# A change to a kernel

A Trainium2 kernel in raw Bass. Each change is traced through the code before it is run; then its result is given, and at the end why.

## The inputs

From the reference program:

~~~python
D_MODEL = 1024
BATCH = 1
SEQ = 512
DEPTH = 1
CHUNK = 128
SGU_HEADS = 8
SGU_HEAD_DIM = D_MODEL // SGU_HEADS
SGU_WIDTH = SGU_HEADS * SGU_HEAD_DIM
POOL_WINDOWS = (2, 4, 8, 16)
POOL_GROUPS = len(POOL_WINDOWS)
POOL_WIDTH = D_MODEL
POOL_GROUP_DIM = POOL_WIDTH // POOL_GROUPS
N_BRANCHES = 2
SPLIT_SGU = 2 * SGU_WIDTH
SPLIT_POOL = SPLIT_SGU + POOL_WIDTH
IN_WIDTH = SPLIT_POOL + N_BRANCHES * D_MODEL
N_EXPERTS = 16
N_EXPERT_GROUPS = 4
EXPERTS_PER_GROUP = N_EXPERTS // N_EXPERT_GROUPS
TOP_K = 2
D_EXPERT = D_MODEL // 2
N_MOD = 6
EPS = 1e-6
kernel_name = 'hybrid_sgu_pool_grouped_moe_adaln'
_drawn_inputs = setup_inputs
def setup_inputs(seed: int = 0) -> dict:
    key = jax.random.key(seed)
    ks = jax.random.split(key, 24)
    f32 = jnp.float32
    nrm = lambda k, shape, s: jax.random.normal(k, shape, f32) * s
    L, D = DEPTH, D_MODEL
    return {
        'x': nrm(ks[0], (BATCH, SEQ, D), 1.0),
        'c': nrm(ks[1], (BATCH, D), 1.0),
        'w_ada': nrm(ks[2], (L, D, N_MOD * D), 0.5 * D ** -0.5),
        'b_ada': nrm(ks[3], (L, N_MOD * D), 0.02),
        'norm_mix_g': 1.0 + nrm(ks[4], (L, D), 0.02),
        'w_in': nrm(ks[5], (L, D, IN_WIDTH), D ** -0.5),
        'v_norm_g': 1.0 + nrm(ks[6], (L, SGU_WIDTH), 0.02),
        'sgu_w': nrm(ks[7], (L, SGU_HEADS, CHUNK, CHUNK), CHUNK ** -0.5),
        'sgu_b': 1.0 + nrm(ks[8], (L, SGU_HEADS, CHUNK), 0.1),
        'pool_w': nrm(ks[9], (L, POOL_GROUPS, POOL_GROUP_DIM, POOL_GROUP_DIM), POOL_GROUP_DIM ** -0.5),
        'pool_scale': 1.0 + nrm(ks[10], (L, POOL_WIDTH), 0.1),
        'w_branch_a': nrm(ks[11], (L, SGU_WIDTH, D), SGU_WIDTH ** -0.5),
        'w_branch_b': nrm(ks[12], (L, POOL_WIDTH, D), POOL_WIDTH ** -0.5),
        'w_out': nrm(ks[13], (L, D, D), D ** -0.5),
        'norm_ffn_g': 1.0 + nrm(ks[14], (L, D), 0.02),
        'router_w': nrm(ks[15], (D, N_EXPERTS), D ** -0.5),
        'router_bias': nrm(ks[16], (N_EXPERTS,), 0.01),
        'w_exp_gate': nrm(ks[17], (L, N_EXPERTS, D, D_EXPERT), D ** -0.5),
        'w_exp_up': nrm(ks[18], (L, N_EXPERTS, D, D_EXPERT), D ** -0.5),
        'w_exp_down': nrm(ks[19], (L, N_EXPERTS, D_EXPERT, D), D_EXPERT ** -0.5),
        'final_norm_g': 1.0 + nrm(ks[20], (D,), 0.02),
    }
def setup_inputs(seed=0):
    import zlib
    import numpy as np
    out = dict(_drawn_inputs(seed))
    spreads = {}
    factors = {'norm_mix_g': 6.159,
     'v_norm_g': 17.753,
     'final_norm_g': 8.116,
     'norm_ffn_g': 8.0,
     'router_bias': 4.248}
    for name, (base, spread) in spreads.items():
        noise = np.random.default_rng([zlib.crc32(name.encode()), seed]).standard_normal(out[name].shape)
        drawn = base * np.exp(spread * noise) if base else spread * noise
        out[name] = jnp.asarray(drawn.astype(out[name].dtype))
    for name, factor in factors.items():
        out[name] = (out[name] * factor).astype(out[name].dtype)
    return out
~~~

## The kernel

This version passes the check below. Parts that the changes do not touch are left out, as marked.

~~~python
from contextlib import ExitStack
import concourse.bass as bass
from concourse import mybir
F32 = mybir.dt.float32
F32R = mybir.dt.float32r
I32 = mybir.dt.int32
ALU = mybir.AluOpType
ACT = mybir.ActivationFunctionType
AX_X = mybir.AxisListType.X
ds = bass.ds
P = 128
SEQ = 512
NT = SEQ // P
D = 1024
ND = D // P
NH = 8
E = 16
EG = 4
FE = D // 2
NF = FE // P
WINDOWS = (2, 4, 8, 16)
EPS = 1e-6
CH = 2048
CC = CH // ND
RING_A = 4
RING = 6
V0, U0, P0, G0, O0 = 0, 4, 8, 12, 28
M0 = 32
RAW_ADA = 8
RAW_V = RAW_ADA
RAW_G = RAW_V + G0
ADA_PLACE = (0, 1, 2, 3, 5, 6, 8, 9)
V_PLACE = (4, 7, 10, 11)
V_SPLIT = (0, 2, 1, 3)
RAW_O = RAW_G + 32
TILES_MAX = E + 8
LAST_BANK = 2
SKIP = 2048
FIN_X = (4, 5, 6, 8)
def tokens_moe_kernel(nc, A, out):
    w_ada = A["w_ada"][0].rearrange("(k p) n -> p k n", p=P)
    w_in = A["w_in"][0].rearrange("(k p) n -> p k n", p=P)
    w_a = A["w_branch_a"][0].rearrange("(k p) n -> p k n", p=P)
    w_b = A["w_branch_b"][0].rearrange("(k p) n -> p k n", p=P)
    w_out = A["w_out"][0].rearrange("(k p) n -> p k n", p=P)
    w_gate = A["w_exp_gate"][0].rearrange("e (k p) f -> e p k f", p=P)
    w_up = A["w_exp_up"][0].rearrange("e (k p) f -> e p k f", p=P)
    w_down = A["w_exp_down"][0].rearrange("e (k p) n -> e p k n", p=P)
    x_rows = A["x"][0].rearrange("(t p) d -> p t d", p=P)
    out_rows = out[0].rearrange("(t p) d -> p t d", p=P)
    hf_dram = nc.dram_tensor("hf_rows", (SEQ, D), F32, kind="Internal").ap()
    y_dram = nc.dram_tensor("expert_rows", (2 * SEQ, D), F32, kind="Internal").ap()
    hf_out = hf_dram.rearrange("(t p) d -> p t d", p=P)
    y_pairs = y_dram.rearrange("(t p two) d -> t p (two d)", p=P, two=2)
    ctx = ExitStack()
    with ctx:
        def sb(name, shape, dt=F32):
            return ctx.enter_context(nc.sbuf_tensor(name, shape, dt))
        def sem(name):
            return ctx.enter_context(nc.semaphore(name))
        ps = ctx.enter_context(nc.psum_tensor("ps", [P, 8, 512], F32))
        ident = sb("ident", [P, P])
        ones = sb("ones", [P, P])
        before = sb("before", [P, P])
# ... lines 65 to 67 left out
        with nc.sbuf_tensor("hT", [P, 2, ND, SEQ], F32R) as hT:
# ... lines 69 to 71 left out
        aT_last = hgT[:, :, 0:NF, :]
        with nc.sbuf_tensor("below_tail", [P, 3 * D], F32), nc.sbuf_tensor("tail_sel", [P, 2, SEQ], F32R) as tail_sel:
            pass
        with nc.sbuf_tensor("below_sel", [P, 3 * D], F32), nc.sbuf_tensor("sel", [P, NT, P], F32R) as sel:
            pass
        work = sb("work", [P, 5 * D])
        mx = sb("mx", [P, NT * D])
        tmp = sb("tmp", [P, 2 * D])
        iota1 = sb("iota1", [P, P])
        router = sb("router", [P, ND, E])
        cols = sb("cols", [P, 48])
        c_silu = sb("c_silu", [P, ND])
        mod_cols = sb("mod_cols", [P, 16])
        gain = sb("gain", [P, ND])
        stats = sb("stats", [P, 32])
        nrm = sb("nrm", [P, 2 * NT + 1])
        fin_rms = sb("fin_rms", [P, 1])
        eps_col = sb("eps_col", [P, 1])
        root = sb("root", [P, NT + 3])
        inv_count = sb("inv_count", [P, 16])
        bias_row = sb("bias_row", [P, E])
        order = sb("order", [P, 2, EG, EG])
        pos1 = sb("pos1", [P, NT, E])
        info = sb("info", [P, NT, E, 4], F32R)
        base = sb("base", [P, TILES_MAX])
        expert_of = sb("expert_of", [P, 32], I32)
        weights_of = sb("weights_of", [P, 2, TILES_MAX], I32)
        row_w = sb("row_w", [P, TILES_MAX])
        row_dest = sb("row_dest", [P, TILES_MAX], I32)
        tok_idx = sb("tok_idx", [P, 1], I32)
        dest_now = sb("dest_now", [P, 1], I32)
        tail_idx = sb("tail_idx", [P, 2], I32)
        tail_tok = sb("tail_tok", [P, 2])
        iota_i = sb("iota_i", [P, P], I32)
        tok_i = sb("tok_i", [P, NT], I32)
        tok_f = sb("tok_f", [P, NT])
        v = raw[:, 4:6, :].rearrange("p s c -> p (s c)")
        macc_a = raw[:, 4, :].rearrange("p (b n) -> p b n", n=512)
        xT_late = raw[:, 5, :].rearrange("p (k n) -> p k n", n=SEQ)
        macc_b = raw[:, 4:6, :].rearrange("p s c -> p (s c)")
        hf = raw[:, 4:6, :].rearrange("p s (t d) -> p (s t) d", d=D)
        shf, gff = raw[:, 0, 0:D], raw[:, 0, D:2 * D]
        ya = wsplit[:, 2:4, :, :].rearrange("p s a (b n) -> p s (a b) n", n=SEQ)
# ... lines 115 to 129 left out
        y_lo = [wsplit[:, 2 + j, 1, 0:D] for j in range(2)]
        pair = [ps[:, 0:2, :], ps[:, 4:6, :], ps[:, 6:8, :], ps[:, 2:4, :]]
        scaled = raw[:, 2:4, D:2 * D]
        rows_in = sem("rows_in")
# ... lines 134 to 139 left out
        consts, pool_step, causal, cols_t, cols_ready, c_ready = map(
            sem, ("consts", "pool_step", "causal", "cols_t", "cols_ready", "c_ready"))
        maccb_zero, rms_ready, xT_saved = map(sem, ("maccb_zero", "rms_ready", "xT_saved"))
        ws_t, ws_ready, squares, xhat_ready, xT_t, mod_mm, mod_ready, gain_ready = map(
# ... lines 144 to 153 left out
        row_mm, row_ready, o_tile, x2_half = map(sem, ("row_mm", "row_ready", "o_tile", "x2_half"))
        sq2, hf_scaled, hf_ready, hf_saved, hf_t, hfT_ready, logits_mm, expd, mask_ready, pos_mm, tiles_ready = map(
            sem, ("sq2", "hf_scaled", "hf_ready", "hf_saved", "hf_t", "hfT_ready", "logits_mm", "expd", "mask_ready",
                  "pos_mm", "tiles_ready"))
        sel_ready, idx_mm, idx_ready, gathered, hg_t, hg_hi, hg_lo = map(
# ... lines 159 to 164 left out
            sem, ("y_zero", "zero_row", "hg_zero", "tail_sel_ready", "tail_hi", "tail_lo", "tail_mm"))
        y_in = [sem(f"y_in{t}") for t in range(NT)]
        x_tiles = mx[:, :].rearrange("p (t d) -> p t d", t=NT)
        u = mx[:, :].rearrange("p (m n) -> p m n", n=SEQ)
        merged = u
        z0, win_a, win_b = (mx[:, i * (16 + SEQ):(i + 1) * (16 + SEQ)] for i in range(3))
        z = (z0, tmp[:, 0:16 + SEQ])
        pooled = mx[:, 2048:4096].rearrange("p (b k n) -> p b k n", b=2, k=2)
        sig_a = tmp[:, 0:D].rearrange("p (b n) -> p b n", b=2)
        sig_b = tmp[:, D:2 * D].rearrange("p (b n) -> p b n", b=2)
        at = [0]
        def small(n):
            at[0] += n
            return rt[:, at[0] - n:at[0]]
        te_view = lambda a: a.rearrange("p (t e) -> p t e", t=NT)
        r_d, r_p, r_sel, r_top = (small(NT * E) for _ in range(4))
        r_m_all = small((NT + 1) * E)
        r_m = r_m_all[:, 0:NT * E]
        r_d3, r_p3, r_sel3, r_m3 = map(te_view, (r_d, r_p, r_sel, r_m))
        r_4, r_4b, r_4c = (small(NT) for _ in range(3))
        r_gs, r_gr = small(NT * EG), small(NT * EG)
        r_ge, r_gt = (small(NT * E * EG).rearrange("p (g a b) -> p g a b", a=EG, b=EG) for _ in range(2))
        r_cnt, r_x, r_x2, r_x3, r_cum = (small(E) for _ in range(5))
        r_le = small(TILES_MAX * E).rearrange("p (i e) -> p i e", i=TILES_MAX)
        r_n, r_first, r_wrap, r_i = (small(TILES_MAX) for _ in range(4))
        r_extra = small(1)
        sub_ready = sem("sub_ready")
        def mix_hi(act, activation, i):
            for j in range(2):
                m = 2 * (3 - i) + j
                act.wait_ge(mix_mm, 2 * i + j + 1)
                activation(yb[:, 0, m, :], ps[:, 2 * i + j, :], ACT.Copy,
                           scale=cols[:, 24 + m:25 + m]).then_inc(yb_hi, 1)
        def mix_lo(dve, V, i):
            for j in range(2):
                m = 2 * (3 - i) + j
                dve.wait_ge(yb_hi, 2 * i + j + 1)
                V.scalar_tensor_tensor(out=yb[:, 1, m, :], in0=ps[:, 2 * i + j, :], scalar=cols[:, 24 + m:25 + m],
                                       in1=yb[:, 0, m, :].bitcast(F32), op0=ALU.mult,
                                       op1=ALU.subtract).then_inc(yb_lo, 1)
        def turned(act, activation, t):
            for half in range(2):
                act.wait_ge(hf_t, 2 * t + half + 1)
                if t >= 2:
                    act.wait_ge(logits_mm, t - 1)
                activation(hfT[:, t % 2, 4 * half:4 * half + 4, :].rearrange("p k m -> p (k m)"),
                           ps[:, 5 * (t % 2) + half, :], ACT.Copy).then_inc(hfT_ready, 1)
        block = ctx.enter_context(nc.Block())
        def split_slot(n):
            if n == M0 - 1:
                return 4
            if n < U0:
                return V_SPLIT[n]
            return n % 2 if n < M0 else (n - M0 + 2) % RING
        def raw_place(n):
            if n < U0:
                r = V_PLACE[n]
            else:
                r = RAW_V + n if n < G0 else (RAW_O + n - O0 if n >= O0 else None)
            return r % RING_A, 16 * (r // RING_A + 1)
        def wait_reg(engine, semaphore, value, least=1):
            if not isinstance(value, int):
                value = engine.to_reg(value)
            engine.wait_ge(semaphore, least)
            engine.wait_ge(semaphore, value)
        @block.sync
        def _(sp):
            def load(slot, src, k):
                sp.dma_start(raw[:, slot, :].rearrange("p (k n) -> p k n", k=k), src).then_inc(landed[slot], 16)
# ... lines 234 to 240 left out
            def load_ada(i):
                block, kh = i // 2, i % 2
                c0 = D * (1 - block % 2) + 512 * (block // 2)
                load(ADA_PLACE[i] % RING_A, w_ada[:, 4 * kh:4 * kh + 4, c0:c0 + 512], 4)
            def load_v(n):
                half, kh = n % 2, n // 2
                load(V_PLACE[n] % RING_A, w_in[:, 4 * kh:4 * kh + 4, D + half * 512:D + half * 512 + 512], 4)
# ... lines 248 to 266 left out
            for t in range(NT):
                sp.dma_start(y_pairs[t].rearrange("p (a n) -> p a n", n=D),
                             wsT.unsqueeze(1).broadcast_to([P, 2, D])).then_inc(y_zero, 16)
            sp.dma_start(wnat.rearrange("p (h j) -> p h j", h=NH),
                         A["sgu_w"][0].rearrange("h i j -> i h j")).then_inc(wnat_in, 16)
# ... lines 272 to 318 left out
            def part(i, table, chunks, source):
                new = sp.value_load(weights_of[0:1, 0, ds(table, 1)], min_val=0, max_val=1)
                again = sp.value_load(weights_of[0:1, 1, ds(table, 1)], min_val=0, max_val=1)
                with sp.If(new > 0):
                    for c in chunks:
                        wait_reg(sp, lo_ready, i * 6 + (25 + c))
                        src, k = source(c)
                        load(c, src.rearrange("a p k f -> (a p) k f"), k)
                with sp.If(again > 0):
                    for c in chunks:
                        wait_reg(sp, lo_ready, i * 6 + (25 + c))
                        sp.dma_start(signal[:, c, :], A["router_bias"]).then_inc(landed[c], 16)
# ... lines 331 to 335 left out
                part(i, i, range(4), lambda c: ((w_gate if c < 2 else w_up)[ds(e, 1), :, 4 * (c % 2):4 * (c % 2) + 4, :],
                                                4))
                part(i, i - 1, range(4, RING), lambda c: (w_down[ds(e_prev, 1), :, 2 * (c - 4):2 * (c - 4) + 2, :], 2))
            e = sp.value_load(expert_of[0:1, ds(tiles - 1, 1)], min_val=0, max_val=E - 1)
            for c in range(2):
                wait_reg(sp, lo_ready, tiles * 6 + (25 + c))
                load(c, w_down[ds(e, 1), :, 2 * c:2 * c + 2, :].rearrange("a p k f -> (a p) k f"), 2)
            sp.dma_start(gfin, A["final_norm_g"].partition_broadcast(P)).then_inc(gfin_in, 16)
            for t in (1, 3):
                sp.wait_ge(fin_ready, t // 2 + 1)
                sp.dma_start(out_rows[:, t, :], x_tiles[:, t, :]).then_inc(out_done, 16)
            sp.wait_ge(out_done, 16 * NT)
        @block.gpsimd
        def _(pool):
            g = nc.gpsimd
            g.memset(wsT, 0.0).then_inc(zero_row, 1)
            g.memset(ident[:, :], 0.0)
            g.memset(ones[:, :], 1.0)
            g.memset(before[:, :], 1.0)
            g.memset(base[:, :], 0.0)
            g.memset(eps_col[:, :], EPS)
            g.memset(order[:, :, :, :], 1.0)
            g.iota(iota_i[:, :], pattern=[[1, P]], base=1, channel_multiplier=0)
            g.iota(tok_i[:, :], pattern=[[P, NT]], base=0, channel_multiplier=1).then_inc(pool_step, 1)
            pool.wait_ge(pool_step, 1)
            g.affine_select(out=ident[:, :], in_=ident[:, :], compare_op=ALU.not_equal, fill=1.0, base=0,
                            pattern=[[-1, P]], channel_multiplier=1).then_inc(consts, 1)
            g.affine_select(out=before[:, :], in_=before[:, :], compare_op=ALU.is_gt, fill=0.0, base=0,
                            pattern=[[1, P]], channel_multiplier=-1)
            g.affine_select(out=order[:, 0, :, :], in_=order[:, 0, :, :], compare_op=ALU.is_gt, fill=0.0, base=0,
                            pattern=[[1, EG], [-1, EG]], channel_multiplier=0)
            g.affine_select(out=order[:, 1, :, :], in_=order[:, 1, :, :], compare_op=ALU.is_gt, fill=0.0, base=0,
                            pattern=[[-1, EG], [1, EG]], channel_multiplier=0)
            g.tensor_copy(iota1[:, :], iota_i[:, :])
            g.tensor_copy(tok_f[:, :], tok_i[:, :]).then_inc(consts, 1)
            pool.wait_ge(wnat_in, 16)
            w_ihj = wnat.rearrange("p (h j) -> p h j", h=NH)
            g.affine_select(out=w_ihj, in_=w_ihj, compare_op=ALU.is_ge, fill=0.0, base=0,
                            pattern=[[0, NH], [-1, P]], channel_multiplier=1).then_inc(causal, 1)
            for h in range(NH):
                pool.wait_ge(ya_hi, h + 1)
                g.tensor_tensor(ya[:, 1, h, :], u[:, h, :], ya[:, 0, h, :].bitcast(F32),
                                ALU.subtract).then_inc(ya_lo, 1)
            pool.wait_ge(mix_mm, NH)
            g.memset(macc_b, 0.0).then_inc(maccb_zero, 1)
            pool.wait_ge(maccb_zero, 1)
            pool.dma_start(macc_b[0:1, :], A["b_ada"][:, 2 * D:6 * D]).then_inc(bb_in, 16)
            def gather(j):
                wait_reg(pool, idx_ready, j + 1)
                wait_reg(pool, hg_t, j, 0)
                g.indirect_dma_start(out=hg, out_offset=None, in_=hf_dram,
                                     in_offset=bass.IndirectOffsetOnAxis(ap=tok_idx[:, 0:1], axis=0),
                                     bounds_check=SEQ - 1, oob_is_err=False).then_inc(gathered, 16)
            def scatter(j):
                wait_reg(pool, y_ready, j + 1)
                wait_reg(pool, dest_ready, j + 1)
                g.indirect_dma_start(out=y_dram, out_offset=bass.IndirectOffsetOnAxis(ap=dest_now[:, 0:1], axis=0),
                                     in_=y, in_offset=None, bounds_check=2 * SEQ - 1,
                                     oob_is_err=False).then_inc(scattered, 16)
            for c in range(2):
                pool.wait_ge(hi_ready, M0 + c + 1)
                pool.wait_ge(lo_ready, M0 + c)
                g.tensor_tensor(wsplit[:, c + 2, 1, :], raw[:, c + 2, :], wsplit[:, c + 2, 0, :].bitcast(F32),
                                ALU.subtract).then_inc(lo_ready, 1)
            pool.wait_ge(row_ready, 4)
            for t in range(NT - 1):
                pool.wait_ge(hf_scaled, t + 1)
                g.tensor_tensor(hf[:, t, :], hf[:, t, :], shf, ALU.add).then_inc(hf_ready, 1)
            pool.wait_ge(hf_saved, 16 * NT)
            pool.wait_ge(logits_mm, NT)
            g.memset(hg, 0.0).then_inc(hg_zero, 1)
            pool.wait_ge(hg_zero, 1)
            for j in range(4):
                gather(j)
            pool.wait_ge(y_zero, 16 * NT)
            scatter(0)
            pool.wait_ge(tiles_ready, 1)
            tiles = pool.value_load(expert_of[0:1, 31:32], min_val=0, max_val=7) + E
            with pool.Fori(2, tiles - 1) as i:
                gather(i + 2)
                scatter(i - 1)
            wait_reg(pool, gathered, tiles * 16 + 16)
            wait_reg(pool, scattered, tiles * 16 - 32)
            for t in range(NT):
                pool.dma_start(x_tiles[:, t, :], y_pairs[t][:, 0:D], accum_op=ALU.add).then_inc(y_in[t], 16)
            for t in range(NT):
                pool.wait_ge(y_in[t], 16)
                pool.dma_start(x_tiles[:, t, :], y_pairs[t][:, D:2 * D], accum_op=ALU.add).then_inc(y_in[t], 16)
            pool.wait_ge(gfin_in, 16)
            for t in (0, 2):
                pool.wait_ge(fin_x, FIN_X[t])
                g.tensor_tensor(scaled[:, t // 2, :], x_tiles[:, t, :], gfin, ALU.mult).then_inc(fin_gain, 1)
        @block.scalar
        def _(act):
            A_ = nc.scalar.activation
            def hi(n, slot, count, used=None):
                act.wait_ge(landed[slot], count)
                if used is not None:
                    act.wait_ge(chunk_used, used)
                A_(wsplit[:, n, 0, :], raw[:, slot, :], ACT.Copy).then_inc(hi_ready, 1)
            def square_root(col, n):
                A_(root[:, 0:n], stats[:, col:col + n], ACT.Sqrt, bias=eps_col[:, 0:1],
                   scale=1.0 / D).then_inc(rooted, 1)
            def root_table(use):
                A_(root[:, NT + use:NT + use + 1], eps_col[:, :], ACT.Sqrt)
# ... lines 441 to 458 left out
            def h_affine(k):
                act.wait_ge(gain_ready, k // 4 + 1)
                x_k = ps[:, 4 + k, :] if k < 4 else xT_late[:, k - 4, :]
                A_(x_k, x_k, ACT.Identity, scale=gain[:, k:k + 1], bias=mod_cols[:, k:k + 1]).then_inc(h_aff, 1)
            def h_high(k):
                x_k = ps[:, 4 + k, :] if k < 4 else xT_late[:, k - 4, :]
                act.wait_ge(h_aff, k + 1)
                A_(hT[:, 0, k, :], x_k, ACT.Copy).then_inc(h_hi, 1)
            def h_half(k0):
                h_affine(k0)
                for k in range(k0, k0 + 4):
                    if k < k0 + 3:
                        h_affine(k + 1)
                    h_high(k)
# ... lines 473 to 528 left out
                def hi_next(j):
                    act.wait_ge(landed[(j + 1) % 4], (q * 2 + (RAW_G // 4 + 1 + (2 if j == 3 else 0))) * 16)
                    act.wait_ge(chunk_used, q * 4 + (G0 + j))
                    A_(wsplit[:, (j + 1) % 2, 0, :], raw[:, (j + 1) % 4, :], ACT.Copy).then_inc(hi_ready, 1)
# ... lines 533 to 566 left out
            def rows_hi(j):
                act.wait_ge(hg_t, j + 1)
                A_(hgT[:, 0, :, :].rearrange("p k m -> p (k m)"), ps[:, 2:4, :].rearrange("p b n -> p (b n)"),
                   ACT.Copy).then_inc(hg_hi, 1)
            def silu(i, gate_used):
                act.wait_ge(chunk_used, gate_used)
                act.wait_ge(a_ready, i)
                A_(act_g, ps[:, 0, :], ACT.Silu).then_inc(silu_ready, 1)
            def a_hi(i):
                act.wait_ge(a_trans, i + 1)
                A_(aT[:, 0, :, :].rearrange("p k m -> p (k m)"), ps[:, 4, :], ACT.Copy).then_inc(aT_hi, 1)
            def tile(i, gate_used):
                def hi_c(c):
                    act.wait_ge(landed[c], (i + (2, 2, 3, 3, 2, 2)[c] + (13 if c < 4 else 0)) * 16)
                    act.wait_ge(chunk_used, i * 6 + (31 + c))
                    A_(wsplit[:, c, 0, :], raw[:, c, :], ACT.Copy).then_inc(hi_ready, 1)
# ... lines 583 to 598 left out
            def last_hi(c):
                act.wait_ge(landed[c], tiles * 16 + 14 * 16)
                act.wait_ge(chunk_used, tiles * 6 + (25 + c))
                A_(wsplit[:, c, 0, :], raw[:, c, :], ACT.Copy).then_inc(hi_ready, 1)
# ... lines 603 to 630 left out
        def _(dve):
            V = nc.vector
            steps = [0]
            def step(ins):
                steps[0] += 1
                ins.then_inc(chain, 1)
            def done():
                dve.wait_ge(chain, steps[0])
            def lo(n, slot):
                V.tensor_tensor(wsplit[:, n, 1, :], raw[:, slot, :], wsplit[:, n, 0, :].bitcast(F32),
                                ALU.subtract).then_inc(lo_ready, 1)
            def lo_n(n, slot):
                dve.wait_ge(hi_ready, n + 1)
                lo(split_slot(n), slot)
# ... lines 645 to 661 left out
            def root_inverse(col, n, count):
                m, half, z = stats[:, col:col + n], nrm[:, 0:n], nrm[:, NT:NT + n]
                step(V.tensor_scalar(half, m, -0.5 / D, -0.5 * EPS, ALU.mult, ALU.add))
                dve.wait_ge(rooted, count)
                step(V.reciprocal(z, root[:, 0:n]))
                done()
                step(V.tensor_tensor(m, z, z, ALU.mult))
                done()
                step(V.tensor_tensor(m, m, half, ALU.mult))
                done()
                step(V.scalar_tensor_tensor(out=m, in0=m, scalar=1.5, in1=z, op0=ALU.add, op1=ALU.mult))
                done()
            def root_inverse_1(t):
                m, half, z, q = stats[:, 24 + t:25 + t], nrm[:, 0:1], nrm[:, NT:NT + 1], nrm[:, 2 * NT:2 * NT + 1]
                step(V.tensor_scalar(half, m, -0.5 / D, -0.5 * EPS, ALU.mult, ALU.add))
                dve.wait_ge(rooted, 2 + t)
                step(V.reciprocal(z, root[:, t:t + 1]))
                done()
                step(V.scalar_tensor_tensor(out=q, in0=z, scalar=half, in1=z, op0=ALU.mult, op1=ALU.mult))
                done()
                step(V.scalar_tensor_tensor(out=m, in0=q, scalar=1.5, in1=z, op0=ALU.add, op1=ALU.mult))
                done()
            def ada(acc, slot, a):
                for k in range(ND):
                    ins = V.scalar_tensor_tensor(out=acc, in0=raw[:, slot, k * CC:(k + 1) * CC],
                                                 scalar=c_silu[:, k:k + 1], in1=acc, op0=ALU.mult, op1=ALU.add)
                    if k < ND - 1:
                        ins.then_inc(ada_step, 1)
                        dve.wait_ge(ada_step, a * (ND - 1) + (k + 1))
                    else:
                        ins.then_inc(ada_used, 1)
# ... lines 693 to 715 left out
            def modulation(h, bank):
                c = slice(4 * h, 4 * h + 4)
                c8 = slice(8 + 4 * h, 12 + 4 * h)
                dve.wait_ge(mod_mm, h + 1)
                step(V.tensor_tensor(mod_cols[:, c8], ps[:, bank, 0:4], cols[:, 40 + 4 * h:44 + 4 * h], ALU.add))
                step(V.tensor_tensor(mod_cols[:, c], ps[:, bank, 4:8], cols[:, 32 + 4 * h:36 + 4 * h], ALU.add))
                done()
                V.scalar_tensor_tensor(out=gain[:, c], in0=mod_cols[:, c8], scalar=1.0, in1=cols[:, c8],
                                       op0=ALU.add, op1=ALU.mult).then_inc(gain_ready, 1)
            def h_low(k):
                dve.wait_ge(h_hi, k + 1)
                V.tensor_tensor(hT[:, 1, k, :], ps[:, 4 + k, :] if k < 4 else xT_late[:, k - 4, :],
                                hT[:, 0, k, :].bitcast(F32), ALU.subtract).then_inc(h_lo, 1)
            dve.wait_ge(c_ready, 1)
            for i in range(4):
# ... lines 731 to 747 left out
            for n in range(V0, G0):
                if n >= U0 - 1:
                    lo_n(n + 1, (RAW_V + n + 1) % RING_A)
                if n == U0:
# ... lines 752 to 756 left out
                    for t in range(NT):
                        V.tensor_scalar(v[:, t * D:(t + 1) * D], v[:, t * D:(t + 1) * D], stats[:, 16 + t:17 + t],
                                        None, ALU.subtract).then_inc(v_centred, 1)
                    dve.wait_ge(v_square, NT)
                    inv_rms(20, NT)
                    for t in range(NT):
                        V.tensor_scalar(v[:, t * D:(t + 1) * D], v[:, t * D:(t + 1) * D], stats[:, 20 + t:21 + t],
                                        None, ALU.mult).then_inc(v_ready, 1)
                if n == P0:
                    dve.wait_ge(bsb_in, 16)
# ... lines 767 to 779 left out
                if n >= P0:
# ... lines 781 to 784 left out
                    for j in range(2):
# ... lines 786 to 801 left out
                        V.tensor_tensor(out_j[:, 0:w - 1], src[:, 16:16 + w - 1], z[j][:, 16:16 + w - 1],
                                        ALU.subtract).then_inc(pooled_ready, 1)
                        dve.wait_ge(pooled_ready, 2 * i + j + 1)
                if n > P0 + 1:
# ... lines 806 to 810 left out
            def merged_lo(k):
                dve.wait_ge(m_hi, k + 1)
                V.tensor_tensor(hT[:, 1, k, :], merged[:, k, :], hT[:, 0, k, :].bitcast(F32),
                                ALU.subtract).then_inc(m_lo, 1)
            def gate_round(q, last=False):
                def lo_next(j):
                    dve.wait_ge(hi_ready, q * 4 + (G0 + j + 2))
                    lo((j + 1) % 2, (j + 1) % 4)
                def ada_next(j):
                    dve.wait_ge(landed[j], (q * 2 + (RAW_G // 4 + 2)) * 16)
                    ada(macc_b[:, ds(q * (4 * CC) + j * CC, CC)], j, q * 4 + j)
# ... lines 822 to 870 left out
            def residual(t, half):
                b = 4 - 4 * half + t
                step(V.tensor_tensor(ps[:, b, :], ps[:, b, :], gm[:, half * 512:half * 512 + 512], ALU.mult))
                done()
                x_h = x_tiles[:, t, half * 512:half * 512 + 512]
                V.tensor_tensor(x_h, ps[:, b, :], x_h, ALU.add).then_inc(x2_half, 1)
            def normed(t):
                dve.wait_ge(sq2, t + 1)
                root_inverse_1(t)
                V.scalar_tensor_tensor(out=hf[:, t, :], in0=x_tiles[:, t, :], scalar=stats[:, 24 + t:25 + t],
                                       in1=gff, op0=ALU.mult, op1=ALU.mult).then_inc(hf_scaled, 1)
            lo_n(O0 + 3, 3)
            def mixed(t, half):
                if t < NT - 1:
                    dve.wait_ge(o_tile, 2 * t + half + 1)
                else:
                    dve.wait_ge(chunk_used, M0 - 1 + half)
                residual(t, half)
# ... lines 889 to 901 left out
            step(V.tensor_scalar(r_4c, tok_f[:, :], 2.0, float(-SKIP), ALU.mult, ALU.add))
            step(V.tensor_scalar(info[:, :, :, 0], tok_f[:, :].unsqueeze(2).broadcast_to([P, NT, E]), float(-SKIP), None,
                                 ALU.add))
            step(V.memset(r_m_all[:, NT * E:], 0.0))
            lg = ps[:, 4, 0:NT * E].rearrange("p (t e) -> p t e", t=NT)
            te = [P, NT, E]
            dve.wait_ge(logits_mm, NT)
            step(V.tensor_reduce(r_4, lg, AX_X, ALU.max))
            done()
            V.tensor_tensor(r_d3, lg, r_4.unsqueeze(2).broadcast_to(te), ALU.subtract).then_inc(sub_ready, 1)
            dve.wait_ge(expd, 1)
            step(V.tensor_reduce(r_4, r_p3, AX_X, ALU.add))
            done()
            step(V.reciprocal(r_4, r_4))
            done()
            step(V.tensor_tensor(r_p3, r_p3, r_4.unsqueeze(2).broadcast_to(te), ALU.mult))
            done()
            dve.wait_ge(bias_in, 16)
            step(V.tensor_tensor(r_sel3, r_p3, bias_row[:, :].unsqueeze(1).broadcast_to(te), ALU.add))
            done()
            def rank(values, n, result):
                pair = [P, n, EG, EG]
                mine = values.unsqueeze(3).broadcast_to(pair)
                other = values.unsqueeze(2).broadcast_to(pair)
                step(V.tensor_tensor(r_ge[:, 0:n], other, mine, ALU.is_ge))
                step(V.tensor_tensor(r_gt[:, 0:n], other, mine, ALU.is_gt))
                done()
                step(V.tensor_tensor(r_ge[:, 0:n], r_ge[:, 0:n],
                                     order[:, 0, :, :].unsqueeze(1).broadcast_to(pair), ALU.mult))
                step(V.tensor_tensor(r_gt[:, 0:n], r_gt[:, 0:n],
                                     order[:, 1, :, :].unsqueeze(1).broadcast_to(pair), ALU.mult))
                done()
                step(V.tensor_tensor(r_ge[:, 0:n], r_ge[:, 0:n], r_gt[:, 0:n], ALU.add))
                done()
                step(V.tensor_reduce(result, r_ge[:, 0:n], AX_X, ALU.add))
                done()
            ge3 = [P, NT * EG, EG]
            sel_g = r_sel.rearrange("p (g e) -> p g e", e=EG)
            top_g = r_top.rearrange("p (g e) -> p g e", e=EG)
            rank(sel_g, NT * EG, top_g)
            step(V.tensor_scalar(r_top, r_top, 2.0, None, ALU.is_lt))
            done()
            step(V.tensor_tensor(r_m, r_sel, r_top, ALU.mult))
            done()
            step(V.tensor_reduce(r_gs, r_m.rearrange("p (g e) -> p g e", e=EG), AX_X, ALU.add))
            done()
            rank(r_gs.rearrange("p (t g) -> p t g", t=NT), NT, r_gr.rearrange("p (t g) -> p t g", t=NT))
            step(V.tensor_scalar(r_gr, r_gr, 1.0, None, ALU.is_lt))
            done()
            V.tensor_tensor(r_m.rearrange("p (g e) -> p g e", e=EG), top_g,
                            r_gr.unsqueeze(2).broadcast_to(ge3), ALU.mult).then_inc(mask_ready, 1)
            dve.wait_ge(mask_ready, 1)
            step(V.tensor_tensor(r_p, r_p, r_m, ALU.mult))
            step(V.tensor_tensor(r_d3, r_m3, iota1[:, 0:E].unsqueeze(1).broadcast_to(te), ALU.mult))
            done()
            step(V.tensor_reduce(r_4, r_p3, AX_X, ALU.add))
            step(V.tensor_reduce(r_4b, r_d3, AX_X, ALU.max))
            done()
            step(V.reciprocal(r_4, r_4))
            step(V.tensor_tensor(r_d3, r_d3, r_4b.unsqueeze(2).broadcast_to(te), ALU.is_equal))
            done()
            step(V.tensor_tensor(r_p3, r_p3, r_4.unsqueeze(2).broadcast_to(te), ALU.mult))
            step(V.tensor_tensor(info[:, :, :, 3], r_d3, r_4c.unsqueeze(2).broadcast_to(te), ALU.add))
            done()
            step(V.tensor_copy(info[:, :, :, 1], r_p3))
            done()
            step(V.tensor_tensor(info[:, :, :, 2], r_p3, info[:, :, :, 1].bitcast(F32), ALU.subtract))
            dve.wait_ge(pos_mm, 1)
            step(V.scalar_tensor_tensor(out=pos1[:, :, :], in0=ps[:, 2, 0:NT * E].rearrange("p (t e) -> p t e", t=NT),
                                        scalar=1.0, in1=r_m3, op0=ALU.add, op1=ALU.mult))
            step(V.tensor_copy(r_cnt, ps[:, 2, NT * E:NT * E + E]))
            done()
            def select(j, e):
                dve.wait_ge(idx_mm, j)
                for t in range(NT):
                    ins = V.tensor_scalar(sel[:, t, :], iota1[:, :], base[:, ds(j, 1)], pos1[:, t, ds(e, 1)],
                                          ALU.add, ALU.is_equal)
                ins.then_inc(sel_ready, 1)
            def indices(j):
                dve.wait_ge(idx_mm, j + 1)
                dve.wait_ge(gathered, j * 16)
                V.tensor_scalar(tok_idx[:, :], ps[:, 7, 0:1], float(SKIP), None, ALU.add)
                V.tensor_reduce(row_w[:, ds(j, 1)], ps[:, 7, 1:3], AX_X, ALU.add)
                V.tensor_scalar(row_dest[:, ds(j, 1)], ps[:, 7, 3:4], float(SKIP), None,
                                ALU.add).then_inc(idx_ready, 1)
            def rows_lo(j):
                dve.wait_ge(hg_hi, j + 1)
                V.tensor_tensor(hgT[:, 1, :, :].rearrange("p k m -> p (k m)"),
                                ps[:, 2:4, :].rearrange("p b n -> p (b n)"),
                                hgT[:, 0, :, :].rearrange("p k m -> p (k m)").bitcast(F32),
                                ALU.subtract).then_inc(hg_lo, 1)
            select(0, 0)
            step(V.tensor_scalar(r_x, r_cnt, float(P), None, ALU.is_gt))
            step(V.tensor_scalar(r_x2, r_cnt, float(2 * P), None, ALU.is_gt))
            step(V.tensor_scalar(r_x3, r_cnt, float(3 * P), None, ALU.is_gt))
            done()
            indices(0)
# ... lines 999 to 1040 left out
            def hidden(i, up_used):
                dve.wait_ge(silu_ready, i + 1)
                dve.wait_ge(chunk_used, up_used)
                dve.wait_ge(a_trans, i)
                V.tensor_tensor(a_t, ps[:, 1, :], act_g, ALU.mult).then_inc(a_ready, 1)
            def a_lo(i):
                dve.wait_ge(aT_hi, i + 1)
                V.tensor_tensor(aT[:, 1, :, :].rearrange("p k m -> p (k m)"), ps[:, 4, :],
                                aT[:, 0, :, :].rearrange("p k m -> p (k m)").bitcast(F32),
                                ALU.subtract).then_inc(aT_lo, 1)
            def destination(j):
                dve.wait_ge(idx_ready, j + 1)
                dve.wait_ge(scattered, j * 16)
                V.tensor_copy(dest_now[:, :], row_dest[:, ds(j, 1)]).then_inc(dest_ready, 1)
            def results(j, used):
                dve.wait_ge(chunk_used, used)
                dve.wait_ge(idx_ready, j + 1)
                dve.wait_ge(scattered, j * 16)
                V.scalar_tensor_tensor(out=y, in0=ps[:, 5:7, :].rearrange("p b n -> p (b n)"),
                                       scalar=row_w[:, ds(j, 1)], in1=gf, op0=ALU.mult,
                                       op1=ALU.mult).then_inc(y_ready, 1)
            def tile(i, e2, up_used, prev, down_used=None):
                def lo_c(c):
                    dve.wait_ge(hi_ready, i * 6 + (37 + c))
                    lo(c, c)
# ... lines 1066 to 1080 left out
            def expert_ahead(i):
                return dve.value_load(expert_of[0:1, ds(i + 2, 1)], min_val=0, max_val=E - 1)
# ... lines 1083 to 1103 left out
            V.tensor_tensor(aT_last[:, 1, :, :].rearrange("p k m -> p (k m)"), ps[:, 4, :],
                            aT_last[:, 0, :, :].rearrange("p k m -> p (k m)").bitcast(F32),
                            ALU.subtract).then_inc(aT_lo, 1)
            dve.wait_ge(chunk_used, tiles * 6 + 30)
            y_53 = ps[:, 5:7, :].rearrange("p b n -> p (b n)")
            V.scalar_tensor_tensor(out=y_53, in0=y_53, scalar=row_w[:, ds(tiles - 2, 1)], in1=gf, op0=ALU.mult,
                                   op1=ALU.mult).then_inc(y_ready, 1)
            dve.wait_ge(tail_hi, 1)
            V.tensor_tensor(y_lo[0], y_53, y_hi[0].bitcast(F32), ALU.subtract).then_inc(tail_lo, 1)
            for half in range(2):
                c = slice(half * 512, half * 512 + 512)
# ... lines 1115 to 1119 left out
                V.tensor_tensor(y_lo[1][:, c], ps[:, LAST_BANK + half, :], y_hi[1][:, c].bitcast(F32),
                                ALU.subtract).then_inc(tail_lo, 1)
            def final_sum(t, half, count):
                dve.wait_ge(tail_mm, count)
                dve.wait_ge(y_in[t], 32)
                x_h = x_tiles[:, t, half * 512:half * 512 + 512]
                V.tensor_tensor(x_h, pair[t][:, half, :], x_h, ALU.add).then_inc(fin_x, 1)
            for half in range(2):
                for t in range(NT - 1):
# ... lines 1129 to 1150 left out
        def _(pe):
            def three(out, w_hi, w_lo, m_hi_, m_lo_, first, last):
                nc.tensor.matmul(out, w_hi, m_hi_, start=first, stop=False)
                nc.tensor.matmul(out, w_hi, m_lo_, start=False, stop=False)
                return nc.tensor.matmul(out, w_lo, m_hi_, start=False, stop=last)
# ... lines 1156 to 1158 left out
            def mod_columns(h, bank):
                pe.wait_ge(ada_used, 4 * h + 4)
                for b in range(2):
                    for m in range(4):
                        mm = nc.tensor.matmul(ps[:, bank, 4 * b + m:4 * b + m + 1],
                                              macc_a[:, 2 * h + b, m * P:(m + 1) * P], ones[:, 0:1],
                                              start=True, stop=True)
                mm.then_inc(mod_mm, 1)
# ... lines 1167 to 1175 left out
            def wblock(s, part, k, width):
                return wsplit[:, s, part, k * width:(k + 1) * width]
# ... lines 1178 to 1190 left out
            def by_feature(s, moving, bank):
                for m in range(2):
                    for k in range(ND):
                        col = k * CC + m * P
                        w_hi, w_lo = wsplit[:, s, 0, col:col + P], wsplit[:, s, 1, col:col + P]
                        mm = three(ps[:, bank + m, :], w_hi, w_lo, moving[:, 0, k, :], moving[:, 1, k, :],
                                   k == 0, k == ND - 1)
                mm.then_inc(chunk_used, 1)
# ... lines 1199 to 1230 left out
            def mix(i):
                g = 3 - i
                pe.wait_ge(pooled_ready, 2 * i + 2)
                pe.wait_ge(wpool_in, 16)
                for dj in range(2):
                    for k in range(2):
                        col = (2 * g + k) * 256 + dj * P
                        mm = nc.tensor.matmul(ps[:, 2 * i + dj, :], raw[:, 4, col:col + P], pooled[:, i % 2, k, :],
                                              start=(k == 0), stop=(k == 1))
                    mm.then_inc(mix_mm, 1)
# ... lines 1241 to 1254 left out
            def row(b, bank):
                nc.tensor.matmul(ps[:, bank, :], ones[:, :], macc_b[:, b * 512:(b + 1) * 512],
                                 start=True, stop=True).then_inc(row_mm, 1)
            def out_tile(n, t):
                s, half, kh = split_slot(n), (n - O0) % 2, (n - O0) // 2
                for k in range(4):
                    kk = 4 * kh + k
                    mm = three(ps[:, 4 - 4 * half + t, :], hT[:, 0, kk, t * P:(t + 1) * P], hT[:, 1, kk, t * P:(t + 1) * P],
                               wblock(s, 0, k, 512), wblock(s, 1, k, 512), kk == 0, kk == ND - 1)
                return mm
# ... lines 1265 to 1293 left out
            def logits(t):
                for k in range(ND):
                    if k % 4 == 0:
                        pe.wait_ge(hfT_ready, 2 * t + k // 4 + 1)
                    mm = nc.tensor.matmul(ps[:, 4, t * E:(t + 1) * E], hfT[:, t % 2, k, :], router[:, k, :],
                                          start=(k == 0), stop=(k == ND - 1))
                mm.then_inc(logits_mm, 1)
            def turn_normed(t):
                pe.wait_ge(hf_ready, t + 1)
                if t < 2:
                    pe.wait_ge(x2_half, 2 * t + 4)
                else:
                    pe.wait_ge(hfT_ready, 2 * t - 2)
                for k in range(ND):
                    mm = nc.tensor.transpose(ps[:, 5 * (t % 2) + k // 4, (k % 4) * P:(k % 4 + 1) * P],
                                             hf[:, t, k * P:(k + 1) * P], ident[:, :])
                    if k % 4 == 3:
                        mm.then_inc(hf_t, 1)
# ... lines 1312 to 1315 left out
            for t in range(2, NT):
                turn_normed(t)
                logits(t)
            pe.wait_ge(mask_ready, 1)
            nc.tensor.matmul(ps[:, 2, 0:(NT + 1) * E], before[:, :], r_m_all, start=True, stop=False)
            for t in range(1, NT + 1):
# ... lines 1322 to 1324 left out
            def index(j, e):
                pe.wait_ge(sel_ready, j + 1)
                pe.wait_ge(idx_ready, j)
                for t in range(NT):
                    mm = nc.tensor.matmul(ps[:, 7, 0:4], sel[:, t, :],
                                          info[:, t, ds(e, 1), :].rearrange("p a n -> p (a n)"),
                                          start=(t == 0), stop=(t == NT - 1))
                mm.then_inc(idx_mm, 1)
            def turn(j):
                pe.wait_ge(gathered, j * 16 + 16)
                pe.wait_ge(hg_lo, j)
                for k in range(ND):
                    mm = nc.tensor.transpose(ps[:, 2 + k // 4, (k % 4) * P:(k % 4 + 1) * P],
                                             hg[:, k * P:(k + 1) * P], ident[:, :])
                mm.then_inc(hg_t, 1)
            def gate_up(i, first_chunk, slot0):
                pe.wait_ge(hg_lo, i + 1)
                for c in range(4):
                    pe.wait_ge(lo_ready, first_chunk + (c + 1))
                    for k in range(4):
                        kk = 4 * (c % 2) + k
                        mm = three(ps[:, c // 2, :], hgT[:, 0, kk, :], hgT[:, 1, kk, :],
                                   wblock(slot0 + c, 0, k, 512), wblock(slot0 + c, 1, k, 512), kk == 0, kk == ND - 1)
                    mm.then_inc(chunk_used, 1)
            def down(i, first_chunk, slot0=4, bank=5, between=None):
                pe.wait_ge(aT_lo, i + 1)
                if bank == 5:
# ... lines 1352 to 1363 left out
            def turn_hidden(i):
                pe.wait_ge(a_ready, i + 1)
                pe.wait_ge(aT_lo, i)
                for k in range(NF):
                    mm = nc.tensor.transpose(ps[:, 4, k * P:(k + 1) * P], a_t[:, k * P:(k + 1) * P], ident[:, :])
                mm.then_inc(a_trans, 1)
            def expert_ahead(i):
                return pe.value_load(expert_of[0:1, ds(i + 2, 1)], min_val=0, max_val=E - 1)
# ... lines 1372 to 1379 left out
            def tile(i, e2):
                gate_up(i, i * 6 + 30, 0)
                index(i + 2, e2)
                turn(i + 1)
                down(i - 1, i * 6 + 34)
                turn_hidden(i)
# ... lines 1386 to 1400 left out
            def tail_add(j, t, half, first, last):
                for part in range(2):
                    mm = nc.tensor.matmul(pair[t][:, half, :], tail_sel[:, j, t * P:(t + 1) * P],
                                          (y_hi, y_lo)[part][j][:, half * 512:half * 512 + 512],
                                          start=first and part == 0, stop=last and part == 1)
                return mm
# ... lines 1407 to 1417 left out
_INS = ["x", "c", "w_ada", "b_ada", "norm_mix_g", "w_in", "v_norm_g", "sgu_w", "sgu_b", "pool_w", "pool_scale",
        "w_branch_a", "w_branch_b", "w_out", "norm_ffn_g", "router_w", "router_bias",
        "w_exp_gate", "w_exp_up", "w_exp_down", "final_norm_g"]
def kernel(**inputs):
# ... lines 1422 to 1427 left out
    for name in _INS:
        a = _np.ascontiguousarray(inputs[name])
        arrays[f"in_{name}"] = a
        aps[name] = nc.dram_tensor(f"in_{name}", a.shape, _mybir.dt.from_np(a.dtype), kind="ExternalInput").ap()
    out = nc.dram_tensor("out_0", (1, SEQ, D), F32, kind="ExternalOutput").ap()
# ... lines 1433 to 1436 left out
~~~

## The check

Each version is built for the chip and then run in the instruction-level simulator with its race detector on. The run must end, and the outputs must be finite and agree with the reference within bounds. A version can fail by a data race, a semaphore race, a deadlock, NaN or inf, wrong values, a read of memory that it has not written, or a refusal by the build. The simulator fills memory that was never written with NaN and refuses most reads of bytes that still belong to an earlier tile. The race detector takes semaphore waits and drains, with what follows from them, as order. Queue order serves between TensorE's matmuls and transposes, except in the row-tile case below; on another engine it does not order a compute instruction's write after an earlier compute instruction's read, whatever the distance. It also counts as data races, when nothing orders them, two engines on one PSUM bank and 32-partition quadrant, reads included; two matmuls from different row tiles of one tiling mode into one bank and quadrant; and two Pool instructions in which different Q7 cores both read or both write the same 16 partitions, the cores being counted from each operand's start partition. A wait on an engine's compute instruction covers its earlier compute instructions. Most reads of SBUF or PSUM bytes last written under another tensor's name are refused, padding included.

## Change 1, to the kernel above

~~~diff
--- before.py
+++ after.py
@@ -36,6 +36,7 @@
 TILES_MAX = E + 8
 LAST_BANK = 2
 SKIP = 2048
+LEAST = 1.1754943508222875e-38
 FIN_X = (4, 5, 6, 8)
 def tokens_moe_kernel(nc, A, out):
     w_ada = A["w_ada"][0].rearrange("(k p) n -> p k n", p=P)
@@ -90,7 +91,7 @@
         root = sb("root", [P, NT + 3])
         inv_count = sb("inv_count", [P, 16])
         bias_row = sb("bias_row", [P, E])
-        order = sb("order", [P, 2, EG, EG])
+        beats = sb("beats", [P, EG, EG])
         pos1 = sb("pos1", [P, NT, E])
         info = sb("info", [P, NT, E, 4], F32R)
         base = sb("base", [P, TILES_MAX])
@@ -183,7 +184,7 @@
         r_d3, r_p3, r_sel3, r_m3 = map(te_view, (r_d, r_p, r_sel, r_m))
         r_4, r_4b, r_4c = (small(NT) for _ in range(3))
         r_gs, r_gr = small(NT * EG), small(NT * EG)
-        r_ge, r_gt = (small(NT * E * EG).rearrange("p (g a b) -> p g a b", a=EG, b=EG) for _ in range(2))
+        r_ge = small(NT * E * EG).rearrange("p (g a b) -> p g a b", a=EG, b=EG)
         r_cnt, r_x, r_x2, r_x3, r_cum = (small(E) for _ in range(5))
         r_le = small(TILES_MAX * E).rearrange("p (i e) -> p i e", i=TILES_MAX)
         r_n, r_first, r_wrap, r_i = (small(TILES_MAX) for _ in range(4))
@@ -354,7 +355,7 @@
             g.memset(before[:, :], 1.0)
             g.memset(base[:, :], 0.0)
             g.memset(eps_col[:, :], EPS)
-            g.memset(order[:, :, :, :], 1.0)
+            g.memset(beats[:, :, :], 1.0)
             g.iota(iota_i[:, :], pattern=[[1, P]], base=1, channel_multiplier=0)
             g.iota(tok_i[:, :], pattern=[[P, NT]], base=0, channel_multiplier=1).then_inc(pool_step, 1)
             pool.wait_ge(pool_step, 1)
@@ -362,10 +363,11 @@
                             pattern=[[-1, P]], channel_multiplier=1).then_inc(consts, 1)
             g.affine_select(out=before[:, :], in_=before[:, :], compare_op=ALU.is_gt, fill=0.0, base=0,
                             pattern=[[1, P]], channel_multiplier=-1)
-            g.affine_select(out=order[:, 0, :, :], in_=order[:, 0, :, :], compare_op=ALU.is_gt, fill=0.0, base=0,
+            g.affine_select(out=beats[:, :, :], in_=beats[:, :, :], compare_op=ALU.is_ge, fill=0.0, base=0,
+                            pattern=[[-1, EG], [1, EG]], channel_multiplier=0).then_inc(pool_step, 1)
+            pool.wait_ge(pool_step, 2)
+            g.affine_select(out=beats[:, :, :], in_=beats[:, :, :], compare_op=ALU.is_ge, fill=LEAST, base=0,
                             pattern=[[1, EG], [-1, EG]], channel_multiplier=0)
-            g.affine_select(out=order[:, 1, :, :], in_=order[:, 1, :, :], compare_op=ALU.is_gt, fill=0.0, base=0,
-                            pattern=[[-1, EG], [1, EG]], channel_multiplier=0)
             g.tensor_copy(iota1[:, :], iota_i[:, :])
             g.tensor_copy(tok_f[:, :], tok_i[:, :]).then_inc(consts, 1)
             pool.wait_ge(wnat_in, 16)
@@ -923,15 +925,10 @@
                 pair = [P, n, EG, EG]
                 mine = values.unsqueeze(3).broadcast_to(pair)
                 other = values.unsqueeze(2).broadcast_to(pair)
-                step(V.tensor_tensor(r_ge[:, 0:n], other, mine, ALU.is_ge))
-                step(V.tensor_tensor(r_gt[:, 0:n], other, mine, ALU.is_gt))
-                done()
-                step(V.tensor_tensor(r_ge[:, 0:n], r_ge[:, 0:n],
-                                     order[:, 0, :, :].unsqueeze(1).broadcast_to(pair), ALU.mult))
-                step(V.tensor_tensor(r_gt[:, 0:n], r_gt[:, 0:n],
-                                     order[:, 1, :, :].unsqueeze(1).broadcast_to(pair), ALU.mult))
-                done()
-                step(V.tensor_tensor(r_ge[:, 0:n], r_ge[:, 0:n], r_gt[:, 0:n], ALU.add))
+                step(V.tensor_tensor(r_ge[:, 0:n], other, mine, ALU.subtract))
+                done()
+                step(V.tensor_tensor(r_ge[:, 0:n], r_ge[:, 0:n], beats[:, :, :].unsqueeze(1).broadcast_to(pair),
+                                     ALU.is_ge))
                 done()
                 step(V.tensor_reduce(result, r_ge[:, 0:n], AX_X, ALU.add))
                 done()
@@ -939,17 +936,15 @@
             sel_g = r_sel.rearrange("p (g e) -> p g e", e=EG)
             top_g = r_top.rearrange("p (g e) -> p g e", e=EG)
             rank(sel_g, NT * EG, top_g)
+            step(V.scalar_tensor_tensor(out=r_m, in0=r_top, scalar=2.0, in1=r_sel, op0=ALU.is_lt, op1=ALU.mult))
             step(V.tensor_scalar(r_top, r_top, 2.0, None, ALU.is_lt))
             done()
-            step(V.tensor_tensor(r_m, r_sel, r_top, ALU.mult))
-            done()
             step(V.tensor_reduce(r_gs, r_m.rearrange("p (g e) -> p g e", e=EG), AX_X, ALU.add))
             done()
             rank(r_gs.rearrange("p (t g) -> p t g", t=NT), NT, r_gr.rearrange("p (t g) -> p t g", t=NT))
-            step(V.tensor_scalar(r_gr, r_gr, 1.0, None, ALU.is_lt))
-            done()
-            V.tensor_tensor(r_m.rearrange("p (g e) -> p g e", e=EG), top_g,
-                            r_gr.unsqueeze(2).broadcast_to(ge3), ALU.mult).then_inc(mask_ready, 1)
+            V.scalar_tensor_tensor(out=r_m.rearrange("p (g e) -> p g e", e=EG),
+                                   in0=r_gr.unsqueeze(2).broadcast_to(ge3), scalar=1.0, in1=top_g, op0=ALU.is_lt,
+                                   op1=ALU.mult).then_inc(mask_ready, 1)
             dve.wait_ge(mask_ready, 1)
             step(V.tensor_tensor(r_p, r_p, r_m, ALU.mult))
             step(V.tensor_tensor(r_d3, r_m3, iota1[:, 0:E].unsqueeze(1).broadcast_to(te), ALU.mult))
~~~

### Trace

1. The hunks, in order.
 - A constant `LEAST = 1.1754943508222875e-38` is added.
 - The SBUF tensor `order` [P, 2, 4, 4] becomes `beats` [P, 4, 4].
 - The scratch `r_gt` (NT*E*EG = 256 floats of `rt`) goes, and `r_ge` stays.
 - The Pool memset goes to `beats`.
 - Two `affine_select` calls on halves of `order` become two on `beats`, with one more increment of `pool_step` and a wait for 2.
 - `rank` becomes a subtract and an `is_ge` against `beats`, with `step`/`done` on `chain`.
 - The product into `r_m` becomes a `scalar_tensor_tensor` placed in front of the in-place `is_lt` on `r_top`. The `tensor_tensor` and its `done()` go.
 - The in-place `is_lt` on `r_gr` and its `done()` go, folded into the last write of `r_m`.

2. Space and addresses. `beats` has 16 floats per partition against 32 before, and the `rt` views use 256 floats less. Nothing grows. The views after `r_ge` move down inside `rt` by 1024 bytes but are all obtained through `small`, so they stay disjoint. `rt` itself is declared in a left-out line; a smaller use of it cannot overflow it.

3. Pool semaphores. The second `iota` raises `pool_step` to 1, and `pool.wait_ge(pool_step, 1)` follows. The first `affine_select` on `beats` raises it to 2, then `pool.wait_ge(pool_step, 2)`. Could the wait for 1 be met by the new increment? That instruction stands behind the wait on the same queue, so no. Could the wait for 2 pass early? Only these two increments are printed, and the second is the first select itself. The chain closes with `pool.wait_ge(pool_step, 2)`.

4. Pool data. The memset of `beats` precedes the `iota` that raises `pool_step`, and a wait on an engine's compute instruction covers its earlier compute instructions, so the first select reads written bytes. The second select reads and rewrites what the first wrote, behind the wait for 2. All operands start at partition 0, so each Q7 core keeps its own 16 partitions, which is the ownership the Trainium skill gives for ordinary Pool work. DVE is covered as before: the later `tok_f` copy carries the second `consts` increment, and both selects precede it. The DVE wait on `consts` is not printed, but `rank` used `order` from the same place, and DVE reads `tok_f` before `rank`.

5. Values in `beats[a, b]`, where a indexes `mine` (`values.unsqueeze(3)`) and b indexes `other`. The first select keeps 1 where -a + b >= 0, else 0. The second keeps the value where a - b >= 0, else `LEAST`.
 - a = 2, b = 0: 0 from the first, kept by the second.
 - a = 2, b = 2: 1.
 - a = 0, b = 3: `LEAST`.

 The old `order[:, 0]` kept 1 where a - b > 0 and multiplied `is_ge`; `order[:, 1]` kept 1 where b > a and multiplied `is_gt`.

6. Does the new comparison give the same rank? For b < a, other - mine >= 0 equals `is_ge`. For b > a, other - mine >= `LEAST` equals `is_gt` if every nonzero difference is at least the smallest normal number. Scores are probabilities plus a bias of about 0.04 in spread, so unequal scores normally differ by far more than 1e-38. For a = b, 0 >= 1 is false. The count is unchanged, and masked group sums behave alike. No wrong value follows here.

7. Order inside `rank`. The subtract writes `r_ge`, `done()`; `is_ge` in place, `done()`; the reduce writes `result`, `done()`. On the second call the subtract overwrites `r_ge` after the first call's reduce has been waited for. `steps[0]` counts each `step` in Python, so `done()` waits for the exact total after removal of some steps. No stale constant is involved in the printed lines.

8. Operand legality. `V.scalar_tensor_tensor` takes an immediate `scalar=2.0` and two SBUF tensors from partition 0, all fp32. The last one uses a broadcast `in0` of shape [P, 16, 4] with `top_g` and `r_m` in the same shape. Both SBUF inputs start in quadrant 0, so the quadrant rule of the Trainium skill's Vector engine page is not touched.

9. The pair after the first `rank`:
 `step(V.scalar_tensor_tensor(out=r_m, in0=r_top, scalar=2.0, in1=r_sel, ...))`
 `step(V.tensor_scalar(r_top, r_top, 2.0, None, ALU.is_lt))`
 `done()`
 The first reads `r_top`, all 64 floats per partition, as raw ranks. The second writes the same 64 floats in place. `step` only attaches `then_inc(chain, 1)`; it waits for nothing. Is there a wait between the two? None: the `done()` stands after both. The `done()` at the end of `rank` covers the reduce into `r_top`, not the reader that comes after it.

10. Does another order stand in? Both are on DVE. The check states that outside TensorE queue order does not order a write after an earlier read, whatever the distance. The flush described in the Trainium skill's Vector engine page is called a start-to-start gap and no data-visibility fence, so it supplies no stated order either. The old code had the in-place write, `done()`, then the reader, then `done()`; the first `done()` was the ordering, and the two accesses were in the other direction. The suspicion follows through: a write of `r_top` after an unordered read of `r_top`.

11. Do the two also conflict on `r_m`? The second does not touch it. The `tensor_reduce` into `r_gs` reads `r_m` after `done()`, which covers both instructions.

12. The last mask write. It reads `r_gr` after the second `rank` ended in `done()`, and `top_g`, whose in-place write was waited for by the `done()` of step 9. It overwrites `r_m`, whose reader, the reduce into `r_gs`, was followed by `done()`. `mask_ready` is raised once, as before, and PE and DVE wait for 1. This place is clean.

13. Weighing. Semaphores, ranks, space and operands close. The remaining fault is the write-after-read on `r_top` between two neighbouring DVE instructions with no wait, present on every schedule because the lines are straight code. In order the values would be right, so wrong values are not the first sign. The forecast is that the race detector reports a data race on `r_top`.

Verdict before the run: it fails with a data race (chance of passing: 5 in 100).

### Result

The version passed the check.

## Why change 1 passed

A near version failed with a data race:

~~~text
RaceCondition: Single-core race (core 0)
READ(beats) without proper synchronization with prior op WRITE(beats) which is Pool instruction #17, but this READ is only synchronized with Pool instructions through #14.
Prior Instruction I-496 :  PL TensorScalarAffineSelect out=[dt.float32@beats_set:[[16, 128], [1, 16]]] in=[R[Pool_zero], dt.float32@beats_set:[[16, 128], [1, 16]]] base=0 pattern=[[-1, 4], [1, 4]] channel_multiplier=0 compare_op=AluOpType.is_ge fill_value=nan 
[cut]
~~~

From that version to this one:

~~~diff
--- before.py
+++ after.py
@@ -365,5 +365,6 @@
                             pattern=[[1, P]], channel_multiplier=-1)
             g.affine_select(out=beats[:, :, :], in_=beats[:, :, :], compare_op=ALU.is_ge, fill=0.0, base=0,
-                            pattern=[[-1, EG], [1, EG]], channel_multiplier=0)
+                            pattern=[[-1, EG], [1, EG]], channel_multiplier=0).then_inc(pool_step, 1)
+            pool.wait_ge(pool_step, 2)
             g.affine_select(out=beats[:, :, :], in_=beats[:, :, :], compare_op=ALU.is_ge, fill=LEAST, base=0,
                             pattern=[[1, EG], [-1, EG]], channel_multiplier=0)
~~~

The easiest place to break was the build of `beats`. The second `affine_select` reads and rewrites in place what the first wrote on the same Pool queue. `.then_inc(pool_step, 1)` on the first and `pool.wait_ge(pool_step, 2)` before the second keep it right.

The near version lacked exactly these, and its message names the first select (`pattern=[[-1, 4], [1, 4]]`) as the unsynchronised WRITE, Pool #17. The READ was covered only through #14. Three Pool instructions back from that select is the second `iota`, which the earlier wait for 1 covers. The reader is likely the second select; the message is cut before naming it. The rule, that a Pool read needs proper synchronization with the Pool write before it, comes from the message.

The values hold too. The diagonal of `beats` is 1, below it 0, above it `LEAST`, so the difference test reproduces `is_ge` for lower indices and `is_gt` for higher ones.

The pair on `r_top`, a reader followed by an in-place `is_lt`, has no wait between and was not reported. The check's printed wording would object to it. Nothing printed explains the pass, and it settles nothing about the chip.

The trace in hindsight. Steps 10 and 13 went wrong: `step(V.scalar_tensor_tensor(out=r_m, in0=r_top, ...))` followed by `step(V.tensor_scalar(r_top, r_top, 2.0, None, ALU.is_lt))` was taken as all but certain to be reported (5 in 100 to pass). Step 9 read the absence of a wait correctly; the near certainty was drawn from the check's general sentence.

Step 10 also cited the Vector engine page too narrowly. That page says the next operation does not start until the pipe empties, though one not held starts earlier, and its measured failures are reads after writes. It shows no failure of a write after a read. The printed code shows that both instructions cover the same 64 floats per partition and that the second first reads what it overwrites. That made the report less than certain, though whether it is why none came is not run.

Steps 3 and 4 did visit the real risk and closed it with the right line, `pool.wait_ge(pool_step, 2)`.

To carry over. When one Pool `affine_select` refines in place what the previous one wrote, check for a wait that covers the first one, or an explicit drain, between them. For an in-place DVE write behind a DVE read of the same bytes, do not treat a report as certain.
